# Loading of the expert down-projection weights: transfer size and semaphores between the sync queue and the tensor engine

A Trainium2 kernel in raw Bass, reviewed for correctness before it was run.

## The reference

~~~python
import math
import jax, jax.numpy as jnp
from jax import lax
import numpy as np
D_MODEL = 1024
BATCH = 1
SEQ = 512
DEPTH = 1
CHUNK = 64
MIX_WIDTH = D_MODEL
ATTN_WIDTH = MIX_WIDTH // 2
ATTN_HEAD_DIM = 64
ATTN_HEADS = ATTN_WIDTH // ATTN_HEAD_DIM
ATTN_KV_HEADS = max(1, ATTN_HEADS // 4)
ATTN_GROUP = ATTN_HEADS // ATTN_KV_HEADS
WINDOW = 128
WIN_CHUNKS = WINDOW // CHUNK
DN_WIDTH = MIX_WIDTH - ATTN_WIDTH
DN_HEAD_DIM = 128
DN_HEADS = DN_WIDTH // DN_HEAD_DIM
DN_CONV_WIDTH = 4
N_EXPERTS = 32
TOP_K = 4
D_FF = D_MODEL
SWIGLU_LIMIT = 7.0
SWIGLU_ALPHA = 1.702
MOE_BLOCK = 128
NORM_EPS = 1e-6
IN_SIZES = (ATTN_HEADS * ATTN_HEAD_DIM, ATTN_KV_HEADS * ATTN_HEAD_DIM, ATTN_KV_HEADS * ATTN_HEAD_DIM,
            DN_WIDTH, DN_WIDTH, DN_WIDTH, DN_WIDTH, DN_HEADS, DN_HEADS)
IN_WIDTH = sum(IN_SIZES)
IN_SPLITS = tuple(int(s) for s in np.cumsum(IN_SIZES)[:-1])
kernel_name = "hybrid_swa_sink_gdn_moe_block"
def rms_norm(x, w):
    xf = x.astype(jnp.float32)
    y = xf * lax.rsqrt(jnp.mean(xf * xf, axis=-1, keepdims=True) + NORM_EPS)
    return (y * w.astype(jnp.float32)).astype(x.dtype)
def l2_norm(x):
    return x * lax.rsqrt(jnp.sum(x * x, axis=-1, keepdims=True) + NORM_EPS)
def swa_sink_attention(q, k, v, sinks):
    Bsz, S = q.shape[0], q.shape[1]
    nc = S // CHUNK
    qc = q.reshape(Bsz, nc, CHUNK, ATTN_KV_HEADS, ATTN_GROUP, ATTN_HEAD_DIM)
    kc = k.reshape(Bsz, nc, CHUNK, ATTN_KV_HEADS, ATTN_HEAD_DIM)
    vc = v.reshape(Bsz, nc, CHUNK, ATTN_KV_HEADS, ATTN_HEAD_DIM)
    def band(t):
        parts = [jnp.pad(t, ((0, 0), (j, 0), (0, 0), (0, 0), (0, 0)))[:, :nc]
                 for j in range(WIN_CHUNKS - 1, -1, -1)]
        return jnp.concatenate(parts, axis=2)
    kb, vb = band(kc), band(vc)
    shift = jnp.repeat(jnp.arange(WIN_CHUNKS - 1, -1, -1), CHUNK)
    valid = jnp.arange(nc)[:, None] >= shift[None, :]
    s = jnp.einsum('bnqhgd,bnkhd->bnhgqk', qc, kb).astype(jnp.float32) * (ATTN_HEAD_DIM ** -0.5)
    s = jnp.where(valid[None, :, None, None, None, :], s, -jnp.inf)
    sink = jnp.broadcast_to(
        sinks.astype(jnp.float32).reshape(ATTN_KV_HEADS, ATTN_GROUP)[None, None, :, :, None, None],
        s.shape[:-1] + (1,))
    p = jax.nn.softmax(jnp.concatenate([s, sink], axis=-1), axis=-1)[..., :-1]
    o = jnp.einsum('bnhgqk,bnkhd->bnqhgd', p.astype(v.dtype), vb)
    return o.reshape(Bsz, S, ATTN_HEADS * ATTN_HEAD_DIM)
def causal_depthwise_conv(x, w):
    return lax.conv_general_dilated(
        x, w[:, None, :].astype(x.dtype), window_strides=(1,),
        padding=[(DN_CONV_WIDTH - 1, 0)], dimension_numbers=('NWC', 'WIO', 'NWC'),
        feature_group_count=x.shape[-1])
def chunked_gated_delta_rule(q, k, v, g, beta):
    Bsz, S, H, Dk = q.shape
    Dv = v.shape[-1]
    nc = S // CHUNK
    def chunks(t):
        return jnp.moveaxis(t.reshape((Bsz, nc, CHUNK, H) + t.shape[3:]), 3, 1)
    q = chunks(q) * (Dk ** -0.5)
    k = chunks(k)
    v = chunks(v)
    beta = chunks(beta)
    g = jnp.cumsum(chunks(g), axis=-1)
    tri = jnp.tril(jnp.ones((CHUNK, CHUNK), dtype=bool))
    tri_strict = jnp.tril(jnp.ones((CHUNK, CHUNK), dtype=bool), -1)
    decay = jnp.exp(jnp.where(tri, g[..., :, None] - g[..., None, :], -jnp.inf))
    k_beta = k * beta[..., None]
    lower = jnp.where(tri_strict, jnp.einsum('bhncd,bhnsd->bhncs', k_beta, k) * decay, 0.0)
    eye = jnp.eye(CHUNK, dtype=jnp.float32)
    rhs = jnp.concatenate([v * beta[..., None], k_beta * jnp.exp(g)[..., None]], axis=-1)
    sol = lax.linalg.triangular_solve(lower + eye, rhs, left_side=True, lower=True,
                                      unit_diagonal=True)
    u, w = sol[..., :Dv], sol[..., Dv:]
    intra = jnp.where(tri, jnp.einsum('bhncd,bhnsd->bhncs', q, k) * decay, 0.0)
    q_decayed = q * jnp.exp(g)[..., None]
    g_last = g[..., -1]
    k_to_end = k * jnp.exp(g_last[..., None] - g)[..., None]
    def step(state, xs):
        q_c, k_c, u_c, w_c, intra_c, gl_c = xs
        v_new = u_c - jnp.einsum('bhck,bhkv->bhcv', w_c, state)
        o_c = (jnp.einsum('bhck,bhkv->bhcv', q_c, state)
               + jnp.einsum('bhcs,bhsv->bhcv', intra_c, v_new))
        state = state * jnp.exp(gl_c)[..., None, None] + jnp.einsum('bhck,bhcv->bhkv', k_c, v_new)
        return state, o_c
    xs = tuple(jnp.moveaxis(t, 2, 0) for t in (q_decayed, k_to_end, u, w, intra, g_last))
    state0 = jnp.zeros((Bsz, H, Dk, Dv), jnp.float32)
    _, o = lax.scan(step, state0, xs)
    return jnp.transpose(o, (1, 0, 3, 2, 4)).reshape(Bsz, S, H, Dv)
def gated_deltanet(dq, dk, dv, dz, db, da, conv_w, a_log, dt_bias, out_norm_w):
    Bsz, S = dq.shape[0], dq.shape[1]
    qkv = jax.nn.silu(causal_depthwise_conv(jnp.concatenate([dq, dk, dv], axis=-1), conv_w))
    q, k, v = jnp.split(qkv.astype(jnp.float32), 3, axis=-1)
    hs = (Bsz, S, DN_HEADS, DN_HEAD_DIM)
    q = l2_norm(q.reshape(hs))
    k = l2_norm(k.reshape(hs))
    v = v.reshape(hs)
    beta = jax.nn.sigmoid(db.astype(jnp.float32))
    g = -jnp.exp(a_log.astype(jnp.float32)) * jax.nn.softplus(
        da.astype(jnp.float32) + dt_bias.astype(jnp.float32))
    o = chunked_gated_delta_rule(q, k, v, g, beta)
    o = rms_norm(o, out_norm_w) * jax.nn.silu(dz.astype(jnp.float32).reshape(hs))
    return o.reshape(Bsz, S, DN_WIDTH).astype(dq.dtype)
def clamped_swiglu_expert(xb, w_gu, b_gu, w_down, b_down):
    gu = xb @ w_gu + b_gu
    gate = jnp.minimum(gu[:, :D_FF], SWIGLU_LIMIT)
    up = jnp.clip(gu[:, D_FF:], -SWIGLU_LIMIT, SWIGLU_LIMIT)
    act = (up + 1.0) * (gate * jax.nn.sigmoid(gate * SWIGLU_ALPHA))
    return act @ w_down + b_down
def moe_ffn(h, router_w, router_b, w_gu, b_gu, w_down, b_down):
    Bsz, S, D = h.shape
    T = Bsz * S
    P = T * TOP_K
    ht = h.reshape(T, D)
    logits = (ht @ router_w).astype(jnp.float32) + router_b.astype(jnp.float32)
    top_val, top_idx = lax.top_k(logits, TOP_K)
    gates = jax.nn.softmax(top_val, axis=-1)
    pair_expert = top_idx.reshape(P).astype(jnp.int32)
    pair_token = jnp.arange(P, dtype=jnp.int32) // TOP_K
    pair_gate = gates.reshape(P)
    order = jnp.argsort(pair_expert)
    sorted_expert = pair_expert[order]
    counts = jnp.bincount(pair_expert, length=N_EXPERTS)
    padded = (counts + MOE_BLOCK - 1) // MOE_BLOCK * MOE_BLOCK
    start = jnp.cumsum(counts) - counts
    pstart = jnp.cumsum(padded) - padded
    dest = pstart[sorted_expert] + jnp.arange(P, dtype=jnp.int32) - start[sorted_expert]
    n_rows = P + N_EXPERTS * MOE_BLOCK
    n_blocks = n_rows // MOE_BLOCK
    row_token = jnp.zeros((n_rows,), jnp.int32).at[dest].set(pair_token[order])
    row_gate = jnp.zeros((n_rows,), jnp.float32).at[dest].set(pair_gate[order])
    block_expert = jnp.minimum(
        jnp.searchsorted(jnp.cumsum(padded), jnp.arange(n_blocks) * MOE_BLOCK, side='right'),
        N_EXPERTS - 1).astype(jnp.int32)
    xb = ht[row_token].reshape(n_blocks, MOE_BLOCK, D)
    def run_block(args):
        xb_i, e = args
        return clamped_swiglu_expert(xb_i, w_gu[e], b_gu[e], w_down[e], b_down[e])
    yb = lax.map(run_block, (xb, block_expert)).reshape(n_rows, D)
    y = jnp.zeros((T, D), jnp.float32).at[row_token].add(yb.astype(jnp.float32) * row_gate[:, None])
    return y.reshape(Bsz, S, D).astype(h.dtype)
def setup_inputs(seed: int = 0) -> dict:
    key = jax.random.key(seed)
    ks = jax.random.split(key, 18)
    f32 = jnp.float32
    L = DEPTH
    nrm = lambda k, s: jax.random.normal(k, s, f32)
    x = nrm(ks[0], (BATCH, SEQ, D_MODEL))
    norm_mix_w = 1.0 + 0.02 * nrm(ks[1], (L, D_MODEL))
    w_in = nrm(ks[2], (L, D_MODEL, IN_WIDTH)) * D_MODEL ** -0.5
    attn_q_norm_w = 1.0 + 0.02 * nrm(ks[3], (L, ATTN_HEAD_DIM))
    attn_k_norm_w = 1.0 + 0.02 * nrm(ks[4], (L, ATTN_HEAD_DIM))
    attn_sinks = 0.5 * nrm(ks[5], (L, ATTN_HEADS))
    dn_conv_w = nrm(ks[6], (L, DN_CONV_WIDTH, 3 * DN_WIDTH)) * DN_CONV_WIDTH ** -0.5
    dn_a_log = jnp.log(jax.random.uniform(ks[7], (L, DN_HEADS), f32, 1.0, 16.0))
    dt = jnp.exp(jax.random.uniform(ks[8], (L, DN_HEADS), f32, math.log(1e-3), math.log(1e-1)))
    dn_dt_bias = dt + jnp.log(-jnp.expm1(-dt))
    dn_out_norm_w = 1.0 + 0.02 * nrm(ks[9], (L, DN_HEAD_DIM))
    w_out = nrm(ks[10], (L, MIX_WIDTH, D_MODEL)) * MIX_WIDTH ** -0.5
    norm_ffn_w = 1.0 + 0.02 * nrm(ks[11], (L, D_MODEL))
    router_w = nrm(ks[12], (L, D_MODEL, N_EXPERTS)) * D_MODEL ** -0.5
    router_b = 0.01 * nrm(ks[13], (L, N_EXPERTS))
    expert_w_gate_up = nrm(ks[14], (L, N_EXPERTS, D_MODEL, 2 * D_FF)) * D_MODEL ** -0.5
    expert_b_gate_up = 0.01 * nrm(ks[15], (L, N_EXPERTS, 2 * D_FF))
    expert_w_down = nrm(ks[16], (L, N_EXPERTS, D_FF, D_MODEL)) * D_FF ** -0.5
    expert_b_down = 0.01 * nrm(ks[17], (L, N_EXPERTS, D_MODEL))
    return {"x": x, "norm_mix_w": norm_mix_w, "w_in": w_in, "attn_q_norm_w": attn_q_norm_w,
            "attn_k_norm_w": attn_k_norm_w, "attn_sinks": attn_sinks, "dn_conv_w": dn_conv_w,
            "dn_a_log": dn_a_log, "dn_dt_bias": dn_dt_bias, "dn_out_norm_w": dn_out_norm_w,
            "w_out": w_out, "norm_ffn_w": norm_ffn_w, "router_w": router_w, "router_b": router_b,
            "expert_w_gate_up": expert_w_gate_up, "expert_b_gate_up": expert_b_gate_up,
            "expert_w_down": expert_w_down, "expert_b_down": expert_b_down}
def reference(x, norm_mix_w, w_in, attn_q_norm_w, attn_k_norm_w, attn_sinks, dn_conv_w,
              dn_a_log, dn_dt_bias, dn_out_norm_w, w_out, norm_ffn_w, router_w, router_b,
              expert_w_gate_up, expert_b_gate_up, expert_w_down, expert_b_down):
    Bsz, S, _ = x.shape
    h = x
    for l in range(DEPTH):
        u = rms_norm(h, norm_mix_w[l])
        proj = u @ w_in[l]
        aq, ak, av, dq, dk, dv, dz, db, da = jnp.split(proj, IN_SPLITS, axis=-1)
        aq = rms_norm(aq.reshape(Bsz, S, ATTN_HEADS, ATTN_HEAD_DIM), attn_q_norm_w[l])
        ak = rms_norm(ak.reshape(Bsz, S, ATTN_KV_HEADS, ATTN_HEAD_DIM), attn_k_norm_w[l])
        av = av.reshape(Bsz, S, ATTN_KV_HEADS, ATTN_HEAD_DIM)
        attn_out = swa_sink_attention(aq, ak, av, attn_sinks[l])
        dn_out = gated_deltanet(dq, dk, dv, dz, db, da, dn_conv_w[l], dn_a_log[l],
                                dn_dt_bias[l], dn_out_norm_w[l])
        h = h + jnp.concatenate([attn_out, dn_out], axis=-1) @ w_out[l]
        h = h + moe_ffn(rms_norm(h, norm_ffn_w[l]), router_w[l], router_b[l],
                        expert_w_gate_up[l], expert_b_gate_up[l],
                        expert_w_down[l], expert_b_down[l])
    return h
_drawn_inputs = setup_inputs
def setup_inputs(seed=0):
    import zlib
    import numpy as np
    out = dict(_drawn_inputs(seed))
    spreads = {}
    factors = {'attn_q_norm_w': 5.147,
     'attn_k_norm_w': 6.252,
     'attn_sinks': 8.0,
     'expert_b_gate_up': 8.0,
     'expert_b_down': 8.0,
     'dn_out_norm_w': 2.697,
     'router_b': 3.101}
    for name, (base, spread) in spreads.items():
        noise = np.random.default_rng([zlib.crc32(name.encode()), seed]).standard_normal(out[name].shape)
        drawn = base * np.exp(spread * noise) if base else spread * noise
        out[name] = __import__('jax').numpy.asarray(drawn.astype(out[name].dtype))
    for name, factor in factors.items():
        out[name] = (out[name] * factor).astype(out[name].dtype)
    return out
~~~

## The kernel before

This version passed the check below.

Parts that the change does not touch are left out, as marked.

~~~python
from contextlib import ExitStack
import numpy as np
import concourse.bass as bass
from concourse import mybir
from concourse.alu_op_type import AluOpType as ALU
ACT = mybir.ActivationFunctionType
AX = mybir.AxisListType
F32 = mybir.dt.float32
I32 = mybir.dt.int32
U32 = mybir.dt.uint32
P = 128
D = 1024
S = 512
NT = S // P
KD = D // P
HA, DH, KV = 8, 64, 2
HP = HA // KV
CH = 64
NCH = S // CH
HD = 4
NE, TOPK = 32, 4
EPS = 1e-6
BT = 32
MAXB = S * TOPK // BT + NE
QW = 256
HALF = BT // 2
QH = QW // 2
KP = 6
MOST = 20
COLS = S + BT
NC = QW // 32
LIMIT, ALPHA = 7.0, 1.702
SLABS = [(0, 256), (256, 256), (512, 256), (2304, 256), (2560, 264)] + [(768 + 256 * i, 256) for i in (2, 3, 0, 1, 4, 5)]
SLABW = 264
TILE_OF = [4, 5, 6, 7, 0, 1, 2, 3, 8, 9, 10, 11]
NSL = 3
TOKU = 5 * NT
CHU = 12
LEVELS = [16, 32, 64]
def hybrid_block(nc, x, norm_mix_w, w_in, qn_w, kn_w, sinks, conv_w, a_log, dt_bias, out_norm_w, w_out,
                 norm_ffn_w, router_w, router_b, w_gu, b_gu, w_dn, b_dn, out):
    ctx = ExitStack()
    with ctx:
        def sb(name, cols, dt=F32):
            return ctx.enter_context(nc.sbuf_tensor(name, [P, cols], dt))
        sems = {}
        def S_(name):
            if name not in sems:
                sems[name] = ctx.enter_context(nc.semaphore(name))
            return sems[name]
        WE = [sb("W0", 24576), sb("W1", 24576)]
        W0, W1 = WE
        GUW = [w[:, 0:16384].rearrange("p (k n) -> p k n", k=KD) for w in WE]
        DNW = [w[:, 16384:24576].rearrange("p (k n) -> p k n", k=KD) for w in WE]
        ident = sb("ident", P)
        XG = sb("XG", QW)
        XT = sb("XT", 2 * P)
        SIG = sb("SIG", QW)
        AT = sb("AT", 2 * P)
        GUT = sb("GU", 2 * QW)
        GU = GUT[:, :].rearrange("p (g n) -> p g n", g=2)
        BGU = sb("BGU", 2 * QW)
        RAW = sb("RAW", 2 * QH)
        RAWP = [RAW[:, QH * p:QH * p + QH] for p in range(2)]
        HTS = sb("HTS", (KD - KP) * S)[:, :].rearrange("p (k n) -> p k n", k=KD - KP)
        ACC = sb("ACC", KD * COLS)
        ACCV = ACC[:, :].rearrange("p (k n) -> p k n", k=KD)
        YTV = ACCV[:, :, S:COLS]
        LATE = sb("LATE", MAXB + 3 + 2 * NE)
        GATEB = LATE[:, 0:MAXB + 1]
        ORDER = LATE[:, MAXB + 1:MAXB + 1 + NE].bitcast(I32)
        LASTB = LATE[:, MAXB + 1 + NE:MAXB + 2 + 2 * NE].bitcast(I32)
        MARK = LATE[:, MAXB + 2 + 2 * NE:MAXB + 3 + 2 * NE]
        TOK = sb("TOK", 2 * BT, I32)
        GATE = ACCV[:, 0, S:S + NT * TOPK]
        SSH, RSH, FWT = ACCV[:, 1, S:S + 4], ACCV[:, 1, S + 4:S + 8], ACCV[:, 1, S + 8:S + 16]
        SM = ACC[:, 6 * COLS + 96:7 * COLS - BT]
        def small(at, n):
            return SM[:, at:at + n]
        SSX, RSX = small(0, 4), small(4, 4)
        SSA, RNA = small(8, 40), small(48, 40)
        MXS, MNEG, ESK, DEN, RDEN = [small(88 + 4 * i, 4) for i in range(5)]
        SKT = small(108, 4)
        KWT = small(112, 64)
        AL, DTB = small(176, 4), small(180, 4)
        GV, SPT, SPM = small(184, 16), small(200, 16), small(216, 16)
        BETA = small(232, 16)
        GC, GLC = small(248, 16), small(264, 16)
        NGC = small(200, 16)
        EG, EGD, EGL = small(280, 16), small(296, 16), small(312, 16)
        SSK, SCQ2, RSK, SCQ = [small(328 + 16 * i, 16) for i in range(4)]
        SB = small(216, 16)
        SSO, RSO = small(392, 16), small(392, 16)
        X = W0[:, 0:4096].rearrange("p (t n) -> p t n", t=NT)
        CV = [W0[:, 512 * i:512 * i + 512] for i in range(2)]
        SG = [W0[:, 1024 + 512 * i:1536 + 512 * i] for i in range(2)]
        ST = [W0[:, 2048 + 512 * i:2560 + 512 * i] for i in range(2)]
        SGZ = [W0[:, 3072:3328], W0[:, 3584:3840]]
        UT = W0[:, 4096:8192].rearrange("p (k n) -> p k n", k=KD)
        SL = [W0[:, 8192 + i * KD * SLABW:8192 + (i + 1) * KD * SLABW].rearrange("p (k n) -> p k n", k=KD) for i in range(NSL)]
        AQ = W0[:, 14528:17600].rearrange("p (t n) -> p t n", t=NT)
        QNT = W0[:, 17600:19648].rearrange("p (c h q) -> p c h q", c=NCH, h=HP)
        KNT = W0[:, 19648:20160]
        AVS = W0[:, 20160:20544].rearrange("p (i n) -> p i n", i=3)
        MSK = W0[:, 20608:20736]
        TRIU = W0[:, 21376:21504]
        ONES = W0[:, 21504:21632]
        NEGM = W0[:, 21632:21760]
        STATE = W0[:, 21760:22272]
        WO0 = W0[:, 16384:20480].rearrange("p (k n) -> p k n", k=4)
        WO1 = W1[:, 0:4096].rearrange("p (k n) -> p k n", k=4)
        QT = W1[:, 0:2048].rearrange("p (h n) -> p h n", h=HD)
        KTM = W1[:, 2048:4096].rearrange("p (t h n) -> p t h n", t=NT, h=HD)
        OB = W1[:, 4096:6144].rearrange("p (t n) -> p t n", t=NT)
        DZ = W1[:, 6144:8192].rearrange("p (t n) -> p t n", t=NT)
        CAT = W1[:, 20480:24576].rearrange("p (k n) -> p k n", k=KD)
        LTS = W1[:, 14336:16384].rearrange("p (c h n) -> p c h n", c=NT, h=HD)
        TS = W0[:, 0:2048].rearrange("p (c h n) -> p c h n", c=NT, h=HD)
        sys_d = nc.dram_tensor("sys_scratch", (P, 256), F32).ap()
        inv_d = nc.dram_tensor("inv_scratch", (P, 256), F32).ap()
        def slot(w, at):
            return w[:, at:at + 512]
        B = [dict(VA=OB[:, c, :], KA=slot(W1, 22528 + 512 * c), KAT=slot(W1, 12288 + 512 * c), LT=slot(W1, 14336 + 512 * c),
                  INT=slot(W1, 16384 + 512 * c), DEC=slot(W0, 22272 + 512 * c) if c < 3 else slot(W1, 18432),
                  QET=slot(W1, 18944 + 512 * c) if c < 3 else slot(W0, 20736), T=slot(W0, 512 * c), U=slot(W0, 2048 + 512 * c),
                  KBEG=slot(W0, 4096 + 512 * c), KTE=slot(W0, 6144 + 512 * c), USOL=slot(W0, 8192 + 512 * c),
# ... lines 127 to 129 left out
        STATES = [STATE, slot(W0, 24016)]
        SYS = W0[:, 11264:11520]
        SYT = W0[:, 11520:11776]
        SYP = W0[:, 11776:11840]
        SQQ = [B[c]["LT"] for c in range(2)]
        QNB = [W1[:, 8224 + 640 * i:8864 + 640 * i] for i in range(2)]
        PB = [W1[:, 9504 + 512 * i:10016 + 512 * i] for i in range(2)]
        PT = W1[:, 10528:11040]
        SQA = W1[:, 11040:11680]
        NW = W1[:, 11680:12704]
        CWR = W1[0:48, 12704:12832]
        CW = W0[:, 23808:23856]
        ZNW = W0[:, 23856:23984]
        BA = W0[:, 23984:24016].rearrange("p (t n) -> p t n", t=NT)
        SQK = [B[c]["KAT"] for c in range(NT)]
        HN = [W1[:, 4096 + D * t:4096 + D * t + D] for t in range(NT)]
        H = [W1[:, 8192 + D * t:8192 + D * t + D] for t in range(NT)]
        FW = W0[:, 22272:23296]
        RW = W0[:, 23296:23552].rearrange("p (k n) -> p k n", k=KD)
        RB = W0[:, 23552:23584]
        LG = W0[:, 23584:23712].rearrange("p (t n) -> p t n", t=NT)
        MX8 = W0[:, 23712:23744].rearrange("p (t n) -> p t n", t=NT)
        MI8 = W0[:, 23744:23776].bitcast(U32).rearrange("p (t n) -> p t n", t=NT)
        MIF = W0[:, 23776:23808].rearrange("p (t n) -> p t n", t=NT)
        RT = W0[:, 20480:22272]
        OH = RT[:, 0:512].rearrange("p (t k e) -> p t k e", t=NT, k=TOPK)
        MASK = RT[:, 512:640].rearrange("p (t e) -> p t e", t=NT)
        IO32 = RT[:, 640:672]
        IOB = RT[:, 800:800 + MAXB + 1]
        ONE32 = RT[:, 900:932]
        STRU = RT[:, 932:1060]
        ONER = RT[:, 1060:1188]
        TOKM = RT[:, 1188:1192]
        PRE = RT[:, 1428:1556].rearrange("p (t e) -> p t e", t=NT)
        BLKI, TPOS, BLK = RT[:, 1196:1212].bitcast(I32), RT[:, 1212:1228], RT[:, 1228:1244]
        RKI = RT[:, 1276:1292].bitcast(I32)
        NBF, BEF, BSF = [RT[:, 1292 + 32 * i:1324 + 32 * i] for i in range(3)]
        NBI = RT[:, 1388:1420].bitcast(I32)
        SEL = AT[:, 0:P].rearrange("p (t m) -> p t m", t=NT)
        RANK0 = RT[:, 1748:1752]
        KEY, K8, KI8 = RT[:, 672:704], RT[:, 704:712], RT[:, 712:720].bitcast(U32)
        FEW, TOTAL = RT[:, 720:721], RT[:, 721:722]
        MOVED, NBZ, AFTER = RT[:, 724:756], RT[:, 764:796], RT[:, 1752:1784]
        GSUM, GREC = RT[:, 1420:1424], RT[:, 1424:1428]
        BASE = RT[:, 1620:1748].rearrange("p (t e) -> p t e", t=NT)
        LISTS = W0[:, 22272:24080]
        OHB = LISTS[:, 0:512].rearrange("p (t k e) -> p t k e", t=NT, k=TOPK)
        B1 = LISTS[:, 0:NT * TOPK * (MAXB + 1)].rearrange("p (t k b) -> p t k b", t=NT, k=TOPK)
        EQ = GUT[:, :].rearrange("p (t k m) -> p t k m", t=NT, k=TOPK)
        TG = W0[:, 20480:24576].rearrange("p (a n) -> p a n", n=NT * TOPK * BT)[:, 0:8:7, :]
        TGV = [TG[:, i, :].rearrange("p (t k m) -> p t k m", t=NT, k=TOPK) for i in range(2)]
        G4 = LISTS[0:MAXB + 1, 1552:1680]
        TOKP = KEY[0:MAXB + 1, :]
        XGV = XG[:, :].rearrange("p (f c) -> p c f", c=NC)
        XGK = XG[:, :].rearrange("p (k m) -> p k m", k=KD)
        XTV = XT[:, :].rearrange("p (c f) -> p c f", c=NC)
        ATV = AT[:, :].rearrange("p (c f) -> p c f", c=NC)
        PS = [ctx.enter_context(nc.psum_tensor(f"PS{i}", [P, 512], F32))[:, :] for i in range(2)]
        HTP = ctx.enter_context(nc.psum_tensor("HTP", [P, KP, 512], F32))
        PS += [HTP[:, i, :] for i in range(KP)]
        PSC = HTP[:, 2:4, :]
        PA = PS[0:2]
        TA, TB, AO, XP = PS[2], PS[3], PS[6], PS[7]
        RANKS = PS[0][:, 0:NT * NE].rearrange("p (t e) -> p t e", t=NT)
        COUNT = PS[1][:, 480:480 + NE]
        XSP = PS[1][:, 0:QW]
        LISTL, TOKL, GATEL = [PS[1][0:MAXB + 1, a:b] for a, b in ((256, 320), (256, 288), (288, 320))]
        GATEP = PS[1][:, 320:320 + MAXB + 1]
        LGP = [PS[5][:, 0:NE], PS[4][:, 0:NE]]
        GPS, DPS, YG = PS[0], PS[1][:, 0:QW], PS[1][:, QW:2 * QW]
        DPE = PS[7][:, 0:QW]
        GATED, UP = GU[:, 0, :], GU[:, 1, :]
        ACTV = GATED.rearrange("p (f c) -> p c f", c=NC)
        OP = [W0[:, D * t:D * t + D] for t in range(NT)]
        OPS = [PS[i] for i in (2, 3, 4, 5)]
        def bc(v, n):
            a = v.shape[1]
            return v.rearrange("p (a o) -> p a o", o=1).to_broadcast([P, a, n])
        def bm(v, a):
            return v.rearrange("p (o n) -> p o n", o=1).to_broadcast([v.shape[0], a, v.shape[1]])
        def h4(v):
            return v.rearrange("p (h n) -> p h n", h=HD)
        def even(v, lv):
            return v.rearrange("p (h b two s) -> p h b two s", h=HD, two=2, s=LEVELS[lv])[:, :, :, 0, :]
        def compact(v, lv):
            return v[:, 0:HD * P // 2].rearrange("p (h b s) -> p h b s", h=HD, s=LEVELS[lv])
        def within(i, most, why):
            return i if isinstance(i, int) else nc.s_assert_within(i, 0, most, skip_runtime_bounds_check_because=why)
        def tokens_of(engine, i, first, count):
            at = within(i, MAXB, "no routing gives more than MAXB blocks, and one is gathered behind them")
            row = TOK[i:i + 1, first:first + count] if isinstance(i, int) else bass.at_runtime_partition(TOK[0:1, first:first + count], at)
            return nc.values_load_multi_w_load_instructions(row, engines=[engine], min_val=0, max_val=COLS - 1 if first < BT else S - 1,
                                                            skip_runtime_bounds_check_because="a token, or a column behind the last one")[1]
        block = ctx.enter_context(nc.Block())
        def rep(v, n=P):
            return v.partition_broadcast(n)
        GROW, TURN, PROD = 8, 9, 10
        @block.sync
        def _(sp):
            def gu_bias(e, p):
                for q in range(4):
                    sp.dma_start(RAWP[p][q:P:32, :],
                                 b_gu[e].rearrange("(g j h n) -> g h j n", g=2, j=4, h=2)[q // 2, q % 2]).then_inc(S_(f"bias_in{p}"), 16)
            def dn_bias(e, p):
                for h in range(2):
                    sp.dma_start(RAWP[p][4 + h:P:32, :].rearrange("j (c x) -> j c x", c=4),
                                 b_dn[e].rearrange("(h c j x) -> h j c x", h=2, c=4, j=4)[h]).then_inc(S_(f"bias_in{p}"), 16)
            def gu_part(e, p, parts, through=None):
                for q in parts:
                    if through is not None:
                        sp.wait_ge(S_(f"gu_read{q}" if q < 3 else "gu_ps"), through)
                    sp.dma_start(GUW[p][:, 2 * q:2 * q + 2, :],
                                 w_gu[e].rearrange("(p k) n -> p k n", p=P)[:, 2 * q:2 * q + 2, :]).then_inc(S_(f"gu_in{p}{q}"), 16)
            def dn_part(e, p, parts, through=None):
                for q in parts:
                    if through is not None:
                        sp.wait_ge(S_("dn_read"), through) if q == 0 else sp.wait_ge(S_("d_ps"), through + 1)
                    sp.dma_start(DNW[p][:, 4 * q:4 * q + 4, :],
                                 w_dn[e].rearrange("(p k) n -> p k n", p=P)[:, 4 * q:4 * q + 4, :]).then_inc(S_(f"dn_in{p}{q}"), 16)
            def small_parameters():
                sp.dma_start(KWT, rep(kn_w)).then_inc(S_("par_in"), 16)
                sp.dma_start(SIG[:, 0:64], rep(qn_w)).then_inc(S_("par_in"), 16)
                for half in range(2):
                    sp.dma_start(SKT[64 * half:64 * half + 64, :],
                                sinks.rearrange("(g two) -> two g", two=2)[half].partition_broadcast(64),
                                allow_slow_non_contiguous=True).then_inc(S_("par_in"), 16)
                sp.dma_start(AL, rep(a_log)).then_inc(S_("par_in"), 16)
                sp.dma_start(DTB, rep(dt_bias)).then_inc(S_("par_in"), 16)
                sp.dma_start(ZNW, rep(out_norm_w)).then_inc(S_("par_in"), 16)
                sp.dma_start(CWR, conv_w.rearrange("j (t c) -> (j t) c", c=P)).then_inc(S_("par_in"), 16)
            def x_part(t):
                sp.dma_start(X[:, t, :], x[t * P:(t + 1) * P, :]).then_inc(S_(f"x_in{t}"), 16)
            x_part(0)
            sp.dma_start(NW, rep(norm_mix_w)).then_inc(S_("nw_in"), 16)
            for n, (c0, w) in enumerate(SLABS):
                if n == NSL:
                    small_parameters()
                if n >= NSL:
                    m = n - NSL
                    sp.wait_ge(S_("proj_ps"), NT * (m + 1) if m < 5 else TOKU + 2 * (m - 4))
                sp.dma_start(SL[n % NSL][:, :, 0:w],
                             w_in.rearrange("(k p) n -> p k n", p=P)[:, :, c0:c0 + w]).then_inc(S_(f"slab_in{n % NSL}"), 16)
                if n == 0:
                    x_part(1)
                    x_part(2)
                    x_part(3)
                if n == 3:
                    sp.wait_ge(S_("tok_evac"), 3 * NT)
                    for i in range(3):
                        sp.dma_start(AVS[0:64, i, :], AQ[64:P, i, 640:768]).then_inc(S_("avs_in"), 16)
                        sp.dma_start(AVS[64:P, i, :], AQ[0:64, i + 1, 640:768]).then_inc(S_("avs_in"), 16)
            sp.wait_ge(S_("att_out"), NCH)
            for kv in range(KV):
                sp.dma_start(WO0[kv * 64:kv * 64 + 64, :, :],
                             w_out[kv * 256:kv * 256 + 256, :].rearrange("(h d) n -> d h n", h=HP)).then_inc(S_("wo_in"), 16)
            for t in range(NT):
                sp.dma_start(H[t], x[t * P:(t + 1) * P, :]).then_inc(S_("res_in"), 16)
            sp.wait_ge(S_("li"), 2 * NT - 1)
            for i in range(0, 8, 2):
                at = slice(16 * i, 16 * i + 16)
                sp.dma_start(sys_d[at, :].rearrange("s (r j) -> r s j", r=16),
                             LTS[at, :, :, at].rearrange("r c h j -> r (c h) j")).then_inc(S_("sys_moved"), 16)
            sp.wait_ge(S_("sys_moved"), 16 * 8)
            sp.dma_start(SYS, sys_d).then_inc(S_("sys_moved"), 16)
            sp.wait_ge(S_("li"), 2 * NT)
            sp.wait_ge(S_("qet"), NT)
            sp.dma_start(WO1, w_out[512:1024, :].rearrange("(k p) n -> p k n", p=P)).then_inc(S_("wo_in"), 16)
            sp.dma_start(RW, router_w.rearrange("(k p) n -> p k n", p=P)).then_inc(S_("res_in"), 16)
            sp.dma_start(RB, rep(router_b)).then_inc(S_("res_in"), 16)
            sp.dma_start(FWT, norm_ffn_w.rearrange("(k p) -> p k", p=P), allow_slow_non_contiguous=True).then_inc(S_("res_in"), 16)
            sp.wait_ge(S_("sys_done"), 1)
            sp.dma_start(inv_d, SYT).then_inc(S_("sys_moved"), 16)
            sp.wait_ge(S_("t_zero"), NT)
            sp.wait_ge(S_("sys_moved"), 16 * 10)
            for i in range(0, 8, 2):
                at = slice(16 * i, 16 * i + 16)
                sp.dma_start(TS[at, :, :, at].rearrange("r c h j -> r (c h) j"),
                             inv_d[at, :].rearrange("s (r j) -> r s j", r=16)).then_inc(S_("sys_moved"), 16)
            sp.dma_start(FW, rep(norm_ffn_w)).then_inc(S_("res_in"), 16)
            sp.wait_ge(S_("sys_moved"), 16 * 18)
            gu_part(0, 0, [3])
            sp.wait_ge(S_("masks"), 2)
            for p in range(2):
                gu_bias(p, p)
                dn_bias(p, p)
            sp.wait_ge(S_("att_proj"), 2 * NT)
            dn_part(0, 0, [0])
            sp.wait_ge(S_("uw_ps"), 2 * NT)
            gu_part(0, 0, [0])
            sp.wait_ge(S_("kv_ps"), NT - 1)
            gu_part(0, 0, [1])
            sp.wait_ge(S_("vnew"), NT - 1)
            sp.wait_ge(S_("o_ps"), 1)
            gu_part(0, 0, [2])
            sp.wait_ge(S_("o_ps"), NT)
            sp.wait_ge(S_("dn_out"), NT)
            gu_part(1, 1, [3])
            dn_part(1, 1, [0])
            sp.wait_ge(S_("outproj"), 2 * NT)
            gu_part(1, 1, [0])
            dn_part(1, 1, [1])
            sp.wait_ge(S_("hn_ready"), NT)
            sp.wait_ge(S_("ht_ps"), 2 * NT)
            gu_part(1, 1, [2])
            sp.wait_ge(S_("xs_ps"), 1)
            sp.wait_ge(S_("d_ps"), 1)
            gu_part(1, 1, [1])
            sp.wait_ge(S_("tables"), 2)
            sp.wait_ge(S_("lists_done"), 1)
            dn_part(0, 0, [1])
            def reload(at, p):
                through = sp.value_load(LASTB[0:1, bass.ds(at - 2, 1)], min_val=0, max_val=MAXB - 1) + 1
                e = sp.value_load(ORDER[0:1, bass.ds(at, 1)], min_val=0, max_val=NE - 1)
                gu_part(e, p, range(4), through)
                sp.wait_ge(S_("bdn_spread"), through)
                gu_bias(e, p)
                dn_bias(e, p)
                dn_part(e, p, range(2), through)
            with sp.Fori(1, NE // 2) as r:
                reload(2 * r, 0)
                reload(2 * r + 1, 1)
            for t in range(NT):
                sp.wait_ge(S_("op_a"), t + 1)
                sp.dma_start(out[t * P:(t + 1) * P, 0:512], OP[t][:, 0:512]).then_inc(S_("out_done"), 16)
                sp.wait_ge(S_("op_v"), t + 1)
                sp.dma_start(out[t * P:(t + 1) * P, 512:D], OP[t][:, 512:D]).then_inc(S_("out_done"), 16)
            sp.wait_ge(S_("out_done"), 32 * NT)
        @block.gpsimd
        def _(g):
            g.memset(XG[:, :], 0.0).then_inc(S_("p_a"), 1)
            g.memset(ident[:, :], 0.0).then_inc(S_("p_a"), 1)
            g.memset(ONES, 1.0).then_inc(S_("masks"), 1)
            g.memset(RAW[:, :], 0.0).then_inc(S_("masks"), 1)
            g.memset(TRIU, 1.0).then_inc(S_("p_a"), 1)
            g.memset(NEGM, 0.0).then_inc(S_("p_a"), 1)
            g.wait_ge(S_("p_a"), 4)
            g.affine_select(out=ident[:, :], in_=ident[:, :], compare_op=ALU.not_equal, fill=1.0, base=0,
                            pattern=[[-1, P]], channel_multiplier=1).then_inc(S_("masks"), 1)
            g.affine_select(out=TRIU, in_=TRIU, compare_op=ALU.is_ge, fill=0.0, base=0,
                            pattern=[[1, P]], channel_multiplier=-1).then_inc(S_("masks"), 1)
            g.affine_select(out=NEGM, in_=NEGM, compare_op=ALU.is_ge, fill=-1e30, base=0,
                            pattern=[[1, P]], channel_multiplier=-1).then_inc(S_("masks"), 1)
            g.memset(MSK, 0.0).then_inc(S_("p_b"), 1)
            g.wait_ge(S_("p_b"), 1)
            odd = MSK.rearrange("p (b two s) -> p b two s", two=2, s=16)[:, :, 1, :]
            g.memset(odd, 1.0).then_inc(S_("p_b"), 1)
            g.wait_ge(S_("p_b"), 2)
            g.affine_select(out=odd, in_=odd, compare_op=ALU.is_ge, fill=0.0, base=0,
                            pattern=[[-32, 4], [0, 16]], channel_multiplier=1).then_inc(S_("p_b"), 1)
            g.wait_ge(S_("p_b"), 3)
            g.affine_select(out=odd, in_=odd, compare_op=ALU.is_ge, fill=0.0, base=15,
                            pattern=[[32, 4], [0, 16]], channel_multiplier=-1).then_inc(S_("p_b"), 1)
            def q_decayed(c):
                g.wait_ge(S_("eg_row"), c + 1)
                g.tensor_tensor(h4(B[c]["QET"]), h4(B[c]["QET"]), QT[:, :, c * P:(c + 1) * P], ALU.mult).then_inc(S_("qet"), 1)
            def corner_masked(c):
                g.wait_ge(S_("li"), 2 * c + 2)
                g.tensor_tensor(h4(B[c]["CT"]), h4(B[c]["LT"]), bm(MSK, HD), ALU.mult).then_inc(S_("ct"), 1)
            q_decayed(0)
            q_decayed(1)
            q_decayed(2)
            g.wait_ge(S_("p_b"), 4)
            corner_masked(0)
            corner_masked(1)
            g.wait_ge(S_("proj_ps"), TOKU + CHU)
            g.wait_ge(S_("silu"), CHU)
# ... lines 396 to 430 left out
            def add_tokens(i, first=HALF):
                toks = tokens_of(g.engine, i, first, BT - first)
                g.wait_ge(S_("yt_ready"), i + 2)
                if not (isinstance(i, int) and i == 0):
                    g.wait_ge(S_("v_added"), i)
                    g.wait_ge(S_("g_added"), i)
# ... lines 437 to 456 left out
        def _(a):
# ... lines 458 to 669 left out
            def gather(i):
                toks = tokens_of(a.engine, i, BT, BT)
                a.wait_ge(S_("xt_ready"), i)
                for m in range(BT):
                    ins = a.activation(XGK[:, 0:KP, m:m + 1], HTP[:, :, bass.ds(toks[m], 1)], ACT.Copy)
                if not (isinstance(i, int) and i == 1):
                    for m in range(HALF):
                        ins = a.activation(XGK[:, KP:KD, m:m + 1], HTS[:, :, bass.ds(toks[m], 1)], ACT.Copy)
                ins.then_inc(S_("a_gathered"), 1)
            def sigmoid(i):
                a.wait_ge(S_("gate_ready"), i + 1)
                if not (isinstance(i, int) and i == 0):
                    a.wait_ge(S_("act_ready"), i)
                    a.wait_ge(S_("yt_ready"), i)
# ... lines 684 to 702 left out
        def _(pe):
# ... lines 704 to 724 left out
            def tok_unit(n, inside=None):
# ... lines 726 to 732 left out
                for k in range(KD):
                    last = mm(PA[n % 2][:, 0:w], UT[:, k, t * P:(t + 1) * P], SL[s % NSL][:, k, 0:w], k == 0, k == KD - 1)
                    if k == KD // 2 and inside is not None:
                        inside()
                last.then_inc(S_("proj_ps"), 1)
# ... lines 738 to 905 left out
            STEPS = len(LEVELS) * NT
# ... lines 907 to 1074 left out
            pe.wait_ge(S_("mask"), NT)
            mm(COUNT, ONER, MASK[:, 3, :], False, True).then_inc(S_("count_ps"), 1)
            mm(RANKS, STRU, MASK, False, True).then_inc(S_("rank_ps"), 1)
            turned_tokens(1, range(2, NT), 1)
            pe.wait_ge(S_("logits"), NT)
            turned_tokens(2, range(NT), 2)
            pe.wait_ge(S_("sel_ready"), 1)
            for t in range(NT):
                for j in range(4):
                    last = pe.matmul(XSP[32 * j:32 * j + 32, :], SEL[:, t, :], HN[t][:, j * QW:(j + 1) * QW],
                                     start=t == 0, stop=t == NT - 1, tile_position=(0, 32 * j), skip_group_check=True)
            last.then_inc(S_("xs_ps"), 1)
            turned_tokens(3, range(NT), 3)
            pe.wait_ge(S_("hts"), 2)
            turned_tokens(4, range(NT), 4)
            def last_turned():
                turned_tokens(5, range(NT), 5).then_inc(S_("d_ps"), 1)
            def lists():
                pe.wait_ge(S_("t_ready"), 1)
                pe.wait_ge(S_("tg_ready"), 1)
                for t in range(NT):
                    pe.wait_ge(S_("b1_ready"), t + 1)
                    for k in range(TOPK):
                        at = (t * TOPK + k) * BT
                        last = mm(LISTL.rearrange("b (a m) -> b a m", a=2), B1[:, t, k, :], TG[:, :, at:at + BT],
                                  t == 0 and k == 0, t == NT - 1 and k == TOPK - 1)
                last.then_inc(S_("list_ps"), 1)
            between = {0: last_turned, 2: lists}
            def gate_up(i, p, rnd, first_of_expert, first):
                pe.wait_ge(S_("xt_ready"), i + 1)
                if not first:
                    pe.wait_ge(S_("gu_evac"), i)
                for k in range(KD):
                    if first_of_expert and k % 2 == 0:
                        pe.wait_ge(S_(f"gu_in{p}{k // 2}"), rnd)
                    for j in range(4):
                        rhs = GUW[p][:, k, :].rearrange("p (g n) -> p g n", g=2)[:, :, j * QW:(j + 1) * QW]
                        last = pe.matmul(GPS[32 * j:32 * j + 32, :].rearrange("p (g n) -> p g n", g=2),
                                         XT[:, 32 * k:32 * k + 32], rhs,
                                         start=(k == 0), stop=(k == KD - 1), tile_position=(0, 32 * j), skip_group_check=True)
                    if k % 2:
                        last.then_inc(S_(f"gu_read{k // 2}" if k < KD - 1 else "gu_ps"), 1)
                    if first and k in between:
                        between[k]()
            def down(i, p, rnd, to=DPS):
                pe.wait_ge(S_("at_ready"), i + 1)
                if to is DPS:
                    pe.wait_ge(S_("yt_ready"), i + 1)
                pe.wait_ge(S_(f"dn_in{p}0"), rnd)
                for k in range(KD):
                    if k == KD // 2:
                        pe.wait_ge(S_(f"dn_in{p}1"), rnd)
                    for j in range(4):
                        rhs = DNW[p][:, k, :].rearrange("p (c q x) -> p q c x", c=KD, q=4)[:, j]
                        last = pe.matmul(to[32 * j:32 * j + 32, :].rearrange("p (c x) -> p c x", c=KD),
                                         AT[:, 32 * k:32 * k + 32], rhs,
                                         start=(k == 0), stop=(k == KD - 1), tile_position=(0, 32 * j), skip_group_check=True)
                    if k == KD // 2 - 1:
                        last.then_inc(S_("dn_read"), 1)
                last.then_inc(S_("d_ps"), 1)
            def more_blocks(e, p, before, rnd, last):
                if last is None:
                    last = pe.value_load(LASTB[0:1, bass.ds(e, 1)], min_val=0, max_val=MAXB - 1)
                with pe.If(last > before + 1):
                    with pe.Fori(before + 2, last + 1) as i:
                        gate_up(i, p, rnd, False, False)
                        down(i - 1, p, rnd)
                return last
            def expert(e, p, before, rnd, prnd, last=None):
                gate_up(before + 1, p, rnd, True, False)
                down(before, 1 - p, prnd)
                return more_blocks(e, p, before, rnd, last)
            gate_up(0, 0, 16, True, True)
            pe.wait_ge(S_("rows4"), 1)
            pe.transpose(GATEP, G4, ident[0:MAXB + 1, 0:MAXB + 1]).then_inc(S_("gl_ps"), 1)
            pe.wait_ge(S_("tables"), 2)
            last = pe.value_load(LASTB[0:1, 0:1], min_val=0, max_val=MAXB - 1)
            with pe.If(last > 0):
                with pe.Fori(1, last + 1) as i:
                    gate_up(i, 0, 16, False, False)
                    down(i - 1, 0, 16)
            with pe.Fori(0, NE // 2 - 1) as r:
                last = pe.value_load(LASTB[0:1, bass.ds(2 * r, 1)], min_val=0, max_val=MAXB - 1)
                last = expert(2 * r + 1, 1, last, (r + 1) * 16, (r + 1) * 16)
                expert(2 * r + 2, 0, last, (r + 2) * 16, (r + 1) * 16)
            last = pe.value_load(LASTB[0:1, NE - 2:NE - 1], min_val=0, max_val=MAXB - 1)
            end = pe.value_load(LASTB[0:1, NE - 1:NE], min_val=0, max_val=MAXB - 1)
            expert(NE - 1, 1, last, NE * 8, NE * 8, end)
            down(end, 1, NE * 8, DPE)
            for _ in range(26):
                pe.transpose(PS[6][:, 0:P], ident[:, :], ident[:, :])
            pe.wait_ge(S_("v_added"), end + 1)
            pe.wait_ge(S_("g_added"), end + 1)
            for n in range(2 * NT):
                t, half = n // 2, n % 2
                if t >= 2:
                    pe.wait_ge(S_("op_v" if half else "op_a"), t - 1)
                for c in range(4):
                    ins = pe.transpose(OPS[n % 4][:, c * P:(c + 1) * P], ACCV[:, 4 * half + c, t * P:(t + 1) * P], ident[:, :])
                ins.then_inc(S_("op_ps"), 1)
        @block.vector
        def _(v):
            stt, tt, ts = v.scalar_tensor_tensor, v.tensor_tensor, v.tensor_scalar
            chain = [0]
            def link(ins):
                chain[0] += 1
                ins.then_inc(S_("v_chain"), 1)
# ... lines 1182 to 1356 left out
            LOW = SYS.rearrange("s (r j) -> s r j", r=16)
            INV = SYT.rearrange("s (r j) -> s r j", r=16)
# ... lines 1359 to 1505 left out
            v.transpose(XTV, XGV).then_inc(S_("xt_ready"), 1)
            with nc.allow_low_precision(reason="one term of each sum is not zero, a whole number below 4096"):
                link(v.tensor_reduce(RKI.rearrange("p (t k) -> p t k", t=NT), OHB, AX.X, ALU.add))
            link(ts(BLKI, RKI, 5, None, ALU.logical_shift_right))
# ... lines 1510 to 1539 left out
            def activate(i, p, first, before_p=None):
                v.wait_ge(S_("gu_ps"), i + 1)
                if not first:
                    v.wait_ge(S_("at_ready"), i)
                tt(GU, GPS.rearrange("p (g n) -> p g n", g=2), BGU[:, :].rearrange("p (g n) -> p g n", g=2), ALU.add).then_inc(S_("gu_evac"), 1)
# ... lines 1545 to 1554 left out
                v.wait_ge(S_("act_ready"), i + 1)
                if not first:
                    spread_dn_bias(i - 1, before_p)
                    toks = tokens_of(v.engine, i - 1, 0, HALF)
                v.wait_ge(S_("d_ps"), i + 1)
                v.transpose(ATV, ACTV).then_inc(S_("at_ready"), 1)
                if not first:
                    y_evac(i - 1, toks)
            def spread_gu_bias(e, p, rnd):
                v.wait_ge(S_(f"bias_in{p}"), rnd * 6)
                v.sem_inc(S_("passed"), 1)
                for q in range(4):
# ... lines 1567 to 1575 left out
            def y_evac(i, toks, start=DPS):
                v.wait_ge(S_("d_ps"), i + 2)
                stt(out=YG, in0=SIG[:, :], scalar=gate_of(i), in1=start, op0=ALU.mult, op1=ALU.add).then_inc(S_("y_ready"), 1)
                v.wait_ge(S_("y_ready"), i + 1)
                if not (isinstance(i, int) and i == 0):
                    v.wait_ge(S_("g_added"), i)
                    v.wait_ge(S_("v_added"), i)
# ... lines 1583 to 1594 left out
            with v.If(last > 1):
                with v.Fori(2, last + 1) as i:
                    activate(i, 0, False, 0)
            def expert(e, p, before, rnd, last=None):
                spread_gu_bias(e, p, rnd)
                activate(before + 1, p, False, 1 - p)
                if last is None:
                    last = v.value_load(LASTB[0:1, bass.ds(e, 1)], min_val=0, max_val=MAXB - 1)
                with v.If(last > before + 1):
# ... lines 1604 to 1619 left out
_INS = ["x", "norm_mix_w", "w_in", "attn_q_norm_w", "attn_k_norm_w", "attn_sinks", "dn_conv_w", "dn_a_log", "dn_dt_bias",
        "dn_out_norm_w", "w_out", "norm_ffn_w", "router_w", "router_b", "expert_w_gate_up", "expert_b_gate_up",
        "expert_w_down", "expert_b_down"]
def kernel(**inputs):
# ... lines 1624 to 1629 left out
    for name in _INS:
        a = _np.ascontiguousarray(inputs[name])[0]
        arrays[f"in_{name}"] = a
        args.append(nc.dram_tensor(f"in_{name}", a.shape, _mybir.dt.from_np(a.dtype), kind="ExternalInput").ap())
    out = nc.dram_tensor("out_0", (S, D), _mybir.dt.float32, kind="ExternalOutput").ap()
# ... lines 1635 to 1638 left out
~~~

## The change

Each expert's down-projection matrix is now reloaded by one 4 MiB transfer instead of two 2 MiB halves. One semaphore per weight buffer, `dn_in{p}`, replaces the two per-half semaphores, and `dn_read` goes away because the reload waits only for the whole previous down projection through `d_ps`. The first load of each buffer stays in two halves, since the two regions become free at different times, so the tensor engine's threshold is shifted by 16.

~~~diff
--- before.py
+++ after.py
@@ -239,14 +239,12 @@
                     if through is not None:
                         sp.wait_ge(S_(f"gu_read{q}" if q < 3 else "gu_ps"), through)
                     sp.dma_start(GUW[p][:, 2 * q:2 * q + 2, :],
                                  w_gu[e].rearrange("(p k) n -> p k n", p=P)[:, 2 * q:2 * q + 2, :]).then_inc(S_(f"gu_in{p}{q}"), 16)
-            def dn_part(e, p, parts, through=None):
+            def dn_part(e, p, parts):
                 for q in parts:
-                    if through is not None:
-                        sp.wait_ge(S_("dn_read"), through) if q == 0 else sp.wait_ge(S_("d_ps"), through + 1)
                     sp.dma_start(DNW[p][:, 4 * q:4 * q + 4, :],
-                                 w_dn[e].rearrange("(p k) n -> p k n", p=P)[:, 4 * q:4 * q + 4, :]).then_inc(S_(f"dn_in{p}{q}"), 16)
+                                 w_dn[e].rearrange("(p k) n -> p k n", p=P)[:, 4 * q:4 * q + 4, :]).then_inc(S_(f"dn_in{p}"), 16)
             def small_parameters():
                 sp.dma_start(KWT, rep(kn_w)).then_inc(S_("par_in"), 16)
                 sp.dma_start(SIG[:, 0:64], rep(qn_w)).then_inc(S_("par_in"), 16)
                 for half in range(2):
@@ -343,9 +341,10 @@
                 gu_part(e, p, range(4), through)
                 sp.wait_ge(S_("bdn_spread"), through)
                 gu_bias(e, p)
                 dn_bias(e, p)
-                dn_part(e, p, range(2), through)
+                sp.wait_ge(S_("d_ps"), through + 1)
+                sp.dma_start(DNW[p], w_dn[e].rearrange("(p k) n -> p k n", p=P)).then_inc(S_(f"dn_in{p}"), 16)
             with sp.Fori(1, NE // 2) as r:
                 reload(2 * r, 0)
                 reload(2 * r + 1, 1)
             for t in range(NT):
@@ -1119,19 +1118,15 @@
             def down(i, p, rnd, to=DPS):
                 pe.wait_ge(S_("at_ready"), i + 1)
                 if to is DPS:
                     pe.wait_ge(S_("yt_ready"), i + 1)
-                pe.wait_ge(S_(f"dn_in{p}0"), rnd)
+                pe.wait_ge(S_(f"dn_in{p}"), rnd + 16)
                 for k in range(KD):
-                    if k == KD // 2:
-                        pe.wait_ge(S_(f"dn_in{p}1"), rnd)
                     for j in range(4):
                         rhs = DNW[p][:, k, :].rearrange("p (c q x) -> p q c x", c=KD, q=4)[:, j]
                         last = pe.matmul(to[32 * j:32 * j + 32, :].rearrange("p (c x) -> p c x", c=KD),
                                          AT[:, 32 * k:32 * k + 32], rhs,
                                          start=(k == 0), stop=(k == KD - 1), tile_position=(0, 32 * j), skip_group_check=True)
-                    if k == KD // 2 - 1:
-                        last.then_inc(S_("dn_read"), 1)
                 last.then_inc(S_("d_ps"), 1)
             def more_blocks(e, p, before, rnd, last):
                 if last is None:
                     last = pe.value_load(LASTB[0:1, bass.ds(e, 1)], min_val=0, max_val=MAXB - 1)
~~~

## The check

The check is the build for the chip, then a run in the instruction-level simulator with its race detector on. The run must end, and the outputs must be finite and agree with the reference within bounds. The ways it can end:

A. it passes
B. a data race: two accesses to the same memory (SBUF, PSUM or DRAM) that nothing orders, a PSUM bank conflict among them
C. a semaphore race: a wait that different increments can meet, or an increment or clear that is not ordered with a wait and can change what the wait sees
D. deadlock or hang: instructions wait on each other for ever, whether the build finds the cycle, the simulator stops, or the run times out
E. NaN or inf turns up in an output or on the way
F. wrong values: finite, but they differ from the reference by more than the check allows
G. a read of memory that was never written or still holds another tile's data, or an access out of bounds
H. the build refuses the kernel: no space, an operand or instruction that the hardware rules do not allow, or a check of the builder such as low-precision accumulation
I. the chip stops the program with an error

## The review, before the run

**Counts on `dn_in{p}` (highest risk).** The first fill of each buffer is two DMAs, `dn_part(0, 0, [0])` and `[1]`, or `dn_part(1, 1, [0])` and `[1]`. They give 32. Each `reload` adds 16, so after round n (the first fill being n = 1) the value is 16(n+1).
- `down` waits for `rnd + 16` with `rnd` = 16n, the same number.
- Expert 0 passes 16 and waits for 32.
- In the loop, `expert(2 * r + 1, 1, ...)` runs `down(before, 0, (r+1)*16)` for expert 2r, which is round r+1 of buffer 0. The wait is 16(r+2), which matches.
- `expert(2 * r + 2, 0, last, (r + 2) * 16, (r + 1) * 16)` does the same for buffer 1. `more_blocks` uses the expert's own `rnd`.
- At the end, `NE * 8` = 256 gives a wait for 272. The supply is 32 + 15·16 = 272 for each buffer.

**Two DMAs on one semaphore.** The Trainium skill's "DMA: Bandwidth & Descriptors" warns that an intermediate threshold can be met by a mixture of two transfers in flight. No wait asks for 16 here. The lowest is 32, which needs both halves in full. The third transfer cannot add to that count early, because it is issued behind `d_ps`, after the last `down` that waits for 32. Each later reload is separated from the previous round in the same way.

**Overwriting `DNW[p]` while it is read.** `through` is L+1, where L is the last block of expert `at - 2`. `last_turned` adds one to `d_ps`, so `down(L)` brings it to L+2 = `through + 1`. The increment sits on the final matmul (k = 7, j = 3), which completes after the others because matmuls complete in order. The old second half already relied on exactly this wait. The first half now waits later than it did under `dn_read`, so no ordering is lost.

**The first fill.** Issue points are unchanged. Columns 16384:20480 of `W0` follow `att_proj`. Columns 20480:24576, which hold the routing tables and lists, follow `tables` and `lists_done`. A reload covers both regions only after `down` of an earlier expert on that buffer.

**Deadlock.** `down` now needs both halves before k = 0 instead of before k = 4. PE issued nothing between those points that releases `tables` or `lists_done`. The list matmuls and the `GATEP` transpose precede any `down`. In `reload`, SP already blocked on `d_ps >= through + 1` before going on, so its progress condition is unchanged. `down(L)` needs the next expert's `gate_up` in the other buffer, which was filled earlier.

**Leftover users.** The sync block is shown whole, and its four remaining `dn_part` calls pass no `through`. `dn_read` was waited on only there. The shown `down` is the only consumer of `dn_in`. A stale wait in omitted code would hang, but vector and scalar code have no reason to wait for these weights.

**Shape and legality.** `DNW[p]` is [128, 8, 1024], and `w_dn[e].rearrange("(p k) n -> p k n", p=P)` has the same shape and order as the two halves together. Each partition is one 32 KiB run, below the 64 KiB row length that the same skill page names as troublesome. The dynamic index `e` has bounds 0 to 31 as before. The 128-partition outer dimension is kept, and there is no cast.

**Expressions.** `rnd + 16` is another register expression on PE, of the same kind as `i + 1`. Register pressure inside the nested `If`/`Fori` rises slightly at most.

**Numerics and PSUM.** Matmul order, start/stop flags and banks are unchanged. `AT`, `DPS` and `YG` keep their waits on `at_ready`, `yt_ready` and `d_ps`.

The least trusted place is the `rnd + 16` threshold against the mixed first-fill and reload increments. It balances in every round.

A 93%, B 1%, C 2%, D 2%, E 0%, F 0.5%, G 0.5%, H 1%, I 0%.

Forecast: A.

## The result

The version passed the check. It also gave the right result on a Trainium2 chip.

## Which parts matter

Each of these was run through the same check:

- the change without its part at lines 243 to 248 (from `def dn_part(e, p, parts, through=None):`) of the kernel before: deadlocked ("DeadlockException: Deadlock detected! / simulate(): machine quiescent with 43 timeline(s) still parked — deadlock: /   core 0 I-2506: parked on SemWait { wait: SyncWait { sync_type: semaphore, id: 220, ant_name: Some("gate_ready"), wait_mode: sem_ge_reg, wait_value: None, wait_reg: Some("Activation_tmp_2502") }, receive_overhead_ns: 4 }")
- the change without its part at lines 1123 to 1126 (from `pe.wait_ge(S_(f"dn_in{p}0"), rnd)`) of the kernel before: deadlocked ("DeadlockException: Deadlock detected! / simulate(): machine quiescent with 43 timeline(s) still parked — deadlock: /   core 0 I-2506: parked on SemWait { wait: SyncWait { sync_type: semaphore, id: 216, ant_name: Some("gate_ready"), wait_mode: sem_ge_reg, wait_value: None, wait_reg: Some("Activation_tmp_2502") }, receive_overhead_ns: 4 }")

## Why

The risky part is the merged semaphore. Its increments must match the threshold in `down` in every round, and each overwrite must follow the last read of the old weights.

**Counts.** The first fill of a buffer is two DMAs through `dn_part`, each ending in `.then_inc(S_(f"dn_in{p}"), 16)`, so it brings the semaphore to 32. `with sp.Fori(1, NE // 2) as r:` makes 15 trips, and each adds 16 per buffer. After round n (first fill n = 1) the value is 16(n+1).

`down` waits with `pe.wait_ge(S_(f"dn_in{p}"), rnd + 16)`, and its callers pass `rnd` = 16n. Expert 0 waits for 32. Expert 30 is read inside `expert(NE - 1, 1, last, NE * 8, NE * 8, end)`, whose `prnd` of 256 gives a wait for 272. Expert 31, through `down(end, 1, NE * 8, DPE)`, also waits for 272. The supply is 32 + 15·16 = 272.

**Two DMAs on one semaphore.** Both halves of the first fill may be in flight together. No wait asks for 16, and 32 needs every increment of both. The third DMA on that semaphore is issued only after `sp.wait_ge(S_("d_ps"), through + 1)`, so it cannot fill in for a missing half.

**Overwriting.** `through` is L+1 for the last block L of expert `at - 2`. `last_turned` adds one to `d_ps`, and each `down` adds one on its last matmul. After `down(L)` the value is L+2, which is `through + 1`. The old second half waited for the same value. Now the first half also waits for the whole projection, so `dn_read` is not needed.

**What the two partial runs show.** The producer and the consumer had to change together.

- With the old `dn_part` kept, the first fills increment `dn_in{p}0` and `dn_in{p}1`, while `down` waits on `dn_in{p}`. In PE order the wait at the top of `down(0)` comes before that call's `d_ps` increment. In SP order `sp.wait_ge(S_("d_ps"), through + 1)` comes before the reload that increments `dn_in{p}`. PE waits for SP's increment, and SP needs the increment behind PE's wait. The run deadlocked.
- With the old waits kept in `down`, PE waits on `dn_in{p}0` for 16, and no remaining line in the code shown increments that name. In PE order the wait again precedes the `d_ps` increment, so PE stops at the first `down`. This run deadlocked too.

Both messages name an Activation instruction parked on `gate_ready`, the semaphore `sigmoid` waits for. That wait is most likely downstream: in `activate`, the vector engine's `v.wait_ge(S_("d_ps"), i + 1)` needs the `down` that never ended. The messages print one waiter out of 43, so the stalled PE wait is read from the code and not from the tool text.

**Small slips that would break it (not run).** With `rnd` in place of `rnd + 16`, the first `down` could start on the increments of one half. In each later round, `down` could start on the previous round's count, while the reload was still writing. With `through` in place of `through + 1` in the new wait, the reload could begin after `down(L-1)`, while block L still reads the matrix.

**Not settled.** Neither partial run isolates the removal of `dn_read` or the merging of the reload into one DMA. The line-by-line account of those two rests on the code and on the full version passing. Whether the change makes the kernel faster is not shown.

## On a chip

The version also gave the right result on a Trainium2 chip. That run does not show every order in which the completions of the two first-fill halves can interleave on one semaphore. The Trainium skill's "DMA: Bandwidth & Descriptors" says an intermediate value does not tell which bytes have landed, and the waits on `dn_in{p}` avoid that by asking only for full sums.

## The review in hindsight

The review forecast A and was right. The deciding step was the count: "after round n (the first fill being n = 1) the value is 16(n+1)", checked against `rnd + 16` for expert 0, for the loop, for `more_blocks` and for the final 272.

It then closed the hazard of two DMAs on one semaphore by showing that the lowest threshold needs both halves in full. It also showed that the third DMA sits behind `d_ps`. The overwrite was closed with numbers, `down(L)` bringing `d_ps` to L+2, and not by trust in the old wait alone.

Its section on leftover users named a stale wait as a way a rename would hang. The second partial run bears this out: a consumer left on the old semaphore names deadlocked. The first shows the same end for the first-fill producer left on them. No real flaw in the argument shows.

## What to carry to other kernels

When several DMA semaphores are merged into one, change every producer and every consumer together. Here, leaving the first-fill producer or the consumer on the old names deadlocked the kernel. Then add up the increments per round, first fill included, and compare the sum with each threshold from the first trip to the last. If two DMAs share a semaphore, let each wait ask for the full sum of the DMAs that it needs, let no other DMA in flight be able to fill in for a missing part of that sum, and keep the next DMA into the same buffer behind the consumer's completion.
